# A change to a kernel

A Trainium2 kernel in raw Bass. Each change is traced through the code before it is run; then its result is given, and at the end why.

## The inputs

From the reference program:

~~~python
D_MODEL = 1024
BATCH = 1
SEQ = 512
DEPTH = 2
CTX_LEN = 256
GRID_W = 64
EPS = 1e-6
ROPE_BASE = 10000.0
D_FF = 4 * D_MODEL
GDN_HEADS = 4
GDN_DK = 128
GDN_DV = 128
GDN_CHUNK = 64
CONV_W = 5
MLA_HEADS = 4
MLA_Q_RANK = 256
MLA_KV_RANK = 128
MLA_NOPE = 64
MLA_ROPE = 32
MLA_DV = 64
Q_BLOCK = 128
HG_HEADS = 4
HG_DK = 128
HG_DV = 64
HG_CHUNK = 32
D_MIX = GDN_HEADS * GDN_DV + MLA_HEADS * MLA_DV + HG_HEADS * HG_DV
IN_SIZES = (GDN_HEADS * GDN_DK, GDN_HEADS * GDN_DK, GDN_HEADS * GDN_DV, GDN_HEADS * GDN_DV, 2 * GDN_HEADS, 2 * GDN_HEADS,
            MLA_Q_RANK, MLA_KV_RANK, MLA_ROPE,
            HG_HEADS * HG_DK, HG_HEADS * HG_DK, HG_HEADS * HG_DK, HG_HEADS * HG_DV, HG_HEADS * HG_DV)
D_IN = sum(IN_SIZES)
kernel_name = "hybrid_gdn_mla_hgrn2_dit_block"
F32 = jnp.float32
~~~

The reference program's inputs, by name, type and shape:

~~~text
x: float32 [1, 512, 1024]
c: float32 [1, 1024]
ctx: float32 [1, 256, 1024]
c_ctx: float32 [1024]
w_ada: float32 [2, 1024, 6144]
b_ada: float32 [2, 6144]
norm_mix_pre: float32 [2, 1024]
norm_mix_post: float32 [2, 1024]
norm_mlp_pre: float32 [2, 1024]
norm_mlp_post: float32 [2, 1024]
w_in: float32 [2, 1024, 4528]
w_out: float32 [2, 1024, 1024]
gdn_conv: float32 [2, 5, 1536]
gdn_a_log: float32 [2, 2, 4]
gdn_dt_bias: float32 [2, 2, 4]
gdn_norm: float32 [2, 128]
mla_q_norm: float32 [2, 256]
mla_kv_norm: float32 [2, 128]
mla_w_uq: float32 [2, 256, 384]
mla_w_ukv: float32 [2, 128, 512]
hgrn_lb_logits: float32 [2, 2, 512]
hgrn_norm: float32 [2, 64]
w_mlp1: float32 [2, 1024, 4096]
w_mlp2: float32 [2, 4096, 1024]
~~~

## The kernel

This version passes the check below. Parts that the changes do not touch are left out, as marked.

~~~python
import numpy as np
import concourse.bass as bass
from concourse import mybir
from contextlib import ExitStack
D, SEQ, CTX, DEPTH = 1024, 512, 256, 2
TOK = CTX + SEQ
KB = D // 128
FF = 4 * D
FB = FF // 128
CONV_W = 5
NC = TOK // 128
NCC = CTX // 128
# ... lines 13 to 17 left out
LEVELS = [1, 2, 4, 8, 16, 32, 64]
# ... lines 19 to 23 left out
LOADS = []
for _l in range(DEPTH):
    LOADS += [(_l, "qkv", _i) for _i in range(4)] + [(_l, "ba", 0), (_l, "qkv", 4), (_l, "qkv", 5)]
    LOADS += [(_l, "ada", _i) for _i in range(2 * ADA_GDN)] if _l == 0 else []
    LOADS += [(_l, "gate", _i) for _i in range(2)] + [(_l, "hq", _i) for _i in range(2)] + [(_l, "hf", _i) for _i in range(4)]
    LOADS += [(_l, "hi", 0), (_l, "hgate", 0)]
    LOADS += [(_l, "ada", 2 * ADA_GDN + _i) for _i in range(2 * ADA_HGRN)] if _l == 0 else []
    LOADS += [(_l, "cq", 0), (_l, "ckv", 0), (_l, "uq", 0), (_l, "ukv", 0)] + [(_l, "out", _i) for _i in range(4)]
    for _q in range(4):
        LOADS += [(_l, "mlp1", 4 * _q + _i) for _i in range(4)] + [(_l, "mlp2", 4 * _q + _i) for _i in range(4)]
NSLOT = 3
UNITS = ([("norm0", 0)] + [("qkv", i) for i in range(8)] + [("ba", 0), ("qkv", 8), ("qkv", 9), ("gcum", 0)]
# ... lines 36 to 41 left out
         + [("vt", i) for i in range(NC)] + [("out", i) for i in range(KB)] + [("norm1", 0), ("norm2", 0)]
# ... lines 43 to 46 left out
def number(table, layer, what, i=0):
    return layer * len(table) + table.index((what, i))
# ... lines 49 to 51 left out
def out_number(layer, what, i=0):
    return number(NOT_SUMS, layer, what, i) + 1
def trunk_program(nc, x, ctx, c, c_ctx, w_ada, b_ada, norm_mix_pre, norm_mix_post, norm_mlp_pre, norm_mlp_post,
# ... lines 55 to 60 left out
    with stack:
        def sb(name, shape, dt=f32):
            return stack.enter_context(nc.sbuf_tensor(name, shape, dt))
        def sem(name):
            return stack.enter_context(nc.semaphore(name))
# ... lines 66 to 70 left out
        X = sb("residual", [128, KB, TOK])
        Hm, Hm_r = both("modulated", [128, KB, TOK])
        Y, Y_r = both("mixed", [128, KB, TOK])
        R, R_r = both("region", [128, 8, 4 * TOK])
        ring, ring_r = both("weights", [128, NSLOT, 2048])
# ... lines 76 to 79 left out
        A1, A2, G1, G2 = (sb(n, [128, KB, 2]) for n in ("pre_gain1", "pre_gain2", "post_gain1", "post_gain2"))
        cs = sb("silu_c", [128, KB, 2])
        S = sb("state", [128, 2, 512])
# ... lines 83 to 96 left out
        def tokens(ap, lo=0):
            return ap[:, CTX + lo:CTX + TOK]
# ... lines 99 to 104 left out
        Yf = Y[:, :, :].rearrange("p a b -> p (a b)")
        def square_buffer(what, i, n):
            if what in ("norm0", "norm3"):
                return Y[:, i, :]
            if what in ("norm1", "norm2"):
                return blocks((2 if what == "norm1" else 0) + i // 4)[:, i % 4, :]
            if what == "l2":
                return Y[:, i % 4, :]
            return R[:, 6, TOK * (n % 4):TOK * (n % 4 + 1)]
        def root_buffer(what, r):
            return Y[:, 4 + r % 2, :] if what == "l2" else R[:, 7, TOK * (r % 2):TOK * (r % 2 + 1)]
        zpad = [R[:, 6, i * 776:i * 776 + 774] for i in range(2)]
        cacc = [R[:, 7, i * 776:i * 776 + 770] for i in range(2)]
        Rb = R[:, :, :].rearrange("p a b -> p (a b)").rearrange("p (k t) -> p k t", t=TOK)
# ... lines 119 to 124 stand in the diff
        Csb = vb = [piece(0), piece(1)]
        kbg = kend = [piece(2), piece(3)]
        VN = [piece(4), piece(5)]
        beta, la, g_, gl, eg, egl, kd, bg, nbeta, ng = (gd[:, i, :].rearrange("p (c d h) -> p c d h", c=NC, d=2) for i in range(10))
        def s_of(n):
            return S[:, n % 2, :].rearrange("p (h d) -> p h d", h=H)
        def order(d):
            return list(range(NC)) if d == 0 else list(range(NCC))[::-1] + list(range(NCC, NC))[::-1]
        mask_in = sem("mask_in")
        ada_in = [sem(f"ada_in{i}") for i in range(2 * ADA_FIRST)]
        ada_out, ada_row, ada_tr, ada_read = sem("ada_out"), sem("ada_row"), sem("ada_transposed"), sem("ada_read")
        rows_clear = sem("rows_clear")
        rows1_in, vT1_ready = sem("rows1_in"), sem("vecT1_ready")
        const_in, rows_in, x_in, vec_in, rope_in = sem("const_in"), sem("rows_in"), sem("x_in"), sem("vec_in"), sem("rope_in")
        w_in_s = [sem(f"w_loaded{i}") for i in range(NSLOT)]
        w_used = sem("w_used")
        gemm_out, gemm_evac = sem("gemm_out"), sem("gemm_evac")
        sq_ready, sq_used, rs_ready, rs_used = sem("sq_ready"), sem("sq_used"), sem("rs_ready"), sem("rs_used")
        xT_ready, xT_evac, vT_ready = sem("xT_ready"), sem("xT_evac"), sem("vecT_ready")
        consts_ready, vecs_ready, cs_ready, mods_ready = sem("consts_ready"), sem("vecs_ready"), sem("cs_ready"), sem("mods_ready")
        x_ready, xn_ready, h_ready = sem("x_ready"), sem("xn_ready"), sem("h_ready")
        pads_ready, conv_done, silu_done, l2_done = sem("pads_ready"), sem("conv_done"), sem("silu_done"), sem("l2_done")
        la_a, la_v, la_ready, gs_a, gs_v, gs_ready = (sem(n) for n in ("ba_exps", "ba_sums", "la_ready", "g_split", "g_diff", "g_ready"))
        gmask_ready = sem("gmask_ready")
        p1_out, p1_exp_in, p1_exp, p1_done = (sem(n) for n in ("p1_out", "p1_exponents", "p1_decays", "p1_done"))
        c_out, c_evac, b_out, t_ready = (sem(n) for n in ("c_out", "c_evac", "b_out", "t_ready"))
        kbg_ready, w_out_s, wt_ready, eg_exp, qd_ready = (sem(n) for n in ("kbg_ready", "w_out_s", "wt_ready", "eg_exp", "qd_ready"))
        vb_ready, kend_ready, v_out, vn_ready, u_out, s_ready, o_out, o_evac = (
            sem(n) for n in ("vb_ready", "kend_ready", "v_out", "vn_ready", "u_out", "s_ready", "o_out", "o_evac"))
        f_exp, f_done, k_done, lf_done, b_done = (sem(n) for n in ("f_exp", "f_done", "k_done", "lf_done", "b_done"))
        md_ready, me_ready, m_ready, lv_out, lv_evac, eb_ready, hqd_ready = (
            sem(n) for n in ("md_ready", "me_ready", "m_ready", "lv_out", "lv_evac", "eb_ready", "hqd_ready"))
        hu_out, hs_ready, ho_out, ho_evac, lb_a, lb_v, lb_ready = (
            sem(n) for n in ("hu_out", "hs_ready", "ho_out", "ho_evac", "lb_exps", "lb_diff", "lb_ready"))
        y_ready, cn_ready, rope_done, kr_copied = sem("y_ready"), sem("cn_ready"), sem("rope_done"), sem("kr_copied")
# ... lines 160 to 165 stand in the diff
        block = stack.enter_context(nc.Block())
        def lo_of(l):
            return 0 if l < DEPTH - 1 else CTX
        def chunks_out(l):
            return [ci for ci in range(NC) if ci * 128 >= lo_of(l)]
        def segments(lo):
            return ([(0, CTX, 1)] if lo == 0 else []) + [(CTX, TOK, 0)]
        NU, NSQ = len(UNITS), len(SQUARES)
        def att_steps(l):
            return [(qt, h) for qt in chunks_out(l) for h in range(H)]
        ATT0 = [0, len(att_steps(0)), len(att_steps(0)) + len(att_steps(1))]
# ... lines 177 to 184 left out
        def slot(l, what, i=0):
            return LOADS.index((l, what, i)) % NSLOT
        def weights_used(n):
            l, what, i = LOADS[n]
# ... lines 189 to 194 left out
            return gemm_out, out_number(l, *last)
# ... lines 196 to 206 left out
        MB = [R[:, 6, 0:1536], R[:, 6, 1536:3072], Y[:, 4:6, :].rearrange("p a b -> p (a b)")]
# ... lines 208 to 221 left out
        def _(sp):
# ... lines 223 to 230 left out
            for l in range(DEPTH):
                for n, (_, what, i) in [(n, load) for n, load in enumerate(LOADS) if load[0] == l]:
                    if n >= NSLOT:
                        sp.wait_ge(*weights_used(n - NSLOT))
# ... lines 235 to 255 left out
                    sp.dma_start(ring[:, n % NSLOT, 0:ks * wide].rearrange("p (k n) -> p k n", k=ks),
                                 src.rearrange("(k p) n -> p k n", p=128)).then_inc(w_in_s[n % NSLOT], 16)
# ... lines 258 to 263 left out
        def load_rows(eng, l, arrived_sem):
            for t, at, src in ((0, V_BADA, b_ada[l]), (0, V_MIXPRE, norm_mix_pre[l]), (0, V_MIXPOST, norm_mix_post[l]),
# ... lines 266 to 268 left out
                eng.dma_start(rows[at:at + n, 2 * l + t, :], src.rearrange("(r f) -> r f", f=128)).then_inc(arrived_sem, 16)
# ... lines 270 to 276 left out
        def _(pool):
            count = [0]
            def link(ins):
                count[0] += 1
                ins.then_inc(pool_step, 1)
                pool.wait_ge(pool_step, count[0])
            pool.wait_ge(rows_clear, 1)
            load_rows(pool, 1, rows1_in)
            for l in range(DEPTH):
# ... lines 286 to 330 left out
                for d in range(2):
                    pool.wait_ge(b_done, 2 * l + d + 1)
                    for m in range(16):
                        d3, m3 = divmod(16 * d + m - 3, 16)
                        if d3 >= 0:
                            pool.wait_ge(lv_out, NLV * (2 * l + d3) + NC + 3 * (m3 + 1))
                        wide, at = level(d, m)
                        b = part(HB[d], m).rearrange("p h (n s) -> p h n s", s=wide)
                        nc.gpsimd.tensor_tensor(m_piece(d, m).rearrange("p (h n s) -> p h n s", h=H, s=wide), b,
                                                b[:, :, :, at:at + 1].to_broadcast([128, H, 384 // wide, wide]), ALU.subtract).then_inc(md_ready, 1)
                pool.wait_ge(ho_evac, o_count(l, 1, NC - 1))
                pool.dma_start(R[64:96, 7, 2 * TOK:2 * TOK + 2 * SEQ], k_rope).then_inc(rope_in, 16)
                pool.wait_ge(rope_done, 5 * l + 1)
# ... lines 344 to 349 stand in the diff
            def arrived(l, what, i=0):
                n = LOADS.index((l, what, i))
                pe.wait_ge(w_in_s[n % NSLOT], 16 * (n // NSLOT + 1))
                return ring[:, n % NSLOT, :]
            def free_pair(l, what, i=0):
                n = number(UNITS, l, what, i)
                if n >= 4:
                    pe.wait_ge(gemm_evac, n - 3)
                return pair(n)
            def streams(lo):
                return ([(0, CTX)] if lo == 0 else []) + [(CTX, TOK)]
            def project(dst, w, rhs, ks, m0, m, lo=0, first=True, final=True, h_before=None):
                for k in range(ks):
                    if h_before is not None:
                        pe.wait_ge(h_ready, h_before + k + 1)
                    for a, b in streams(lo):
                        last = mm(dst[0:m, CTX + a:CTX + b], w[:, k, m0:m0 + m], rhs[:, k, a:b],
                                  start=(first and k == 0), stop=(final and k == ks - 1))
                return last
            def gemm(l, what, load, units, rhs, lo=0, wide=256, h_before=None):
                w = arrived(l, what, load)[:, 0:KB * wide].rearrange("p (k n) -> p k n", k=KB)
                for j, u in enumerate(units):
                    dst = free_pair(l, what, u)
                    last = project(dst, w, rhs, KB, 128 * j, 128, lo, h_before=h_before)
                    last.then_inc(gemm_out, 1)
            def sum_squares(l, what, n0, n, mat, lo=0):
                dst = free_pair(l, what, n0)
                first = number(SQUARES, l, what, 0 if n > 1 else n0)
                for k in range(n):
                    pe.wait_ge(sq_ready, first + k + 1)
                    sq = square_buffer(what, k if n > 1 else n0, first + k)
                    for a, b in streams(lo):
                        last = mm(dst[:, CTX + a:CTX + b], mat, sq[:, a:b], start=(k == 0), stop=(k == n - 1))
# ... lines 383 to 398 left out
            def ada_half(g, half, w, dst):
                for k in range(4):
                    last = mm(dst, cs[:, 4 * half + k, :], w[:, k, :], start=(half == 0 and k == 0), stop=(half == 1 and k == 3))
# ... lines 402 to 417 left out
            def ada_finish(p, first):
                g = ADA_FIRST + p // 2
                ada_columns(g, ring[:, LOADS.index((0, "ada", p + 1)) % NSLOT, :], 32 * (g % 2), 4 * (p - first))
            for l in range(DEPTH):
                lo = lo_of(l)
# ... lines 423 to 433 left out
                sum_squares(l, "norm0", 0, KB, ones)
                for i in range(4):
                    gemm(l, "qkv", i, [2 * i, 2 * i + 1], Hm, h_before=16 * l if i == 0 else None)
                dst = free_pair(l, "ba")
                w = arrived(l, "ba")[:, 0:KB * 16].rearrange("p (k n) -> p k n", k=KB)
                for ci in range(NC):
                    for k in range(KB):
                        last = mm(dst[:, 512 + 16 * ci:512 + 16 * ci + 16], Hm[:, k, 128 * ci:128 * ci + 128], w[:, k, :],
                                  start=(k == 0), stop=(k == KB - 1))
                last.then_inc(gemm_out, 1)
                gemm(l, "qkv", 4, [8, 9], Hm)
                pe.wait_ge(la_ready, l + 1)
                dst = free_pair(l, "gcum")
                for i, m in enumerate((tri[0], tri[1], ones)):
                    last = mm(dst[:, 512 + 48 * i:512 + 48 * i + 48], m, gd[:, 1, :], start=True, stop=True)
                last.then_inc(gemm_out, 1)
                for u in range(4):
                    sum_squares(l, "l2", u, 1, ones)
                gemm(l, "qkv", 5, [10, 11], Hm)
# ... lines 453 to 456 left out
                for what, src in (("ktr", kT), ("vtr", vT)):
                    for ci in range(NC):
                        dst = free_pair(l, what, ci)
                        for h in range(H):
                            last = tr(dst[:, 512 + 128 * h:512 + 128 * h + 128], src[:, h, 128 * ci:128 * ci + 128], ident)
                        last.then_inc(gemm_out, 1)
                pe.wait_ge(gs_ready, l + 1)
                pe.wait_ge(gemm_evac, number(UNITS, l, "vtr", NC - 1) + 1)
                for d in range(2):
                    base = NC * (2 * l + d)
                    for ci in range(NC):
# ... lines 468 to 474 left out
                        cc = slice(128 * ci, 128 * ci + 128)
                        for h in range(H):
                            mm(ps[:, G, 128 * h:128 * h + 128], la[:, ci, d, h:h + 1].to_broadcast([128, 128]), tri[d], start=True, stop=True)
                        for h in range(H):
                            mm(ps[:, KK, 128 * h:128 * h + 128], kT[:, h, cc], kT[:, h, cc], start=True, stop=True)
                        for h in range(H):
                            last = mm(ps[:, QK, 128 * h:128 * h + 128], kT[:, h, cc], qT[:, h, cc], start=True, stop=True)
# ... lines 482 to 530 left out
                    for n, ci in enumerate(order(d)):
# ... lines 532 to 549 left out
                        if ci in chunks_out(l):
# ... lines 551 to 553 left out
                            for h in range(H):
# ... lines 555 to 557 left out
                                last = mm(o, VN[n % 2][:, h, :], att[:, ci, h, :], start=(n == 0), stop=True)
# ... lines 559 to 563 left out
                for i in range(2):
                    gemm(l, "gate", i, [2 * i, 2 * i + 1], Hm, lo)
                for u in range(4):
                    sum_squares(l, "grms", u, 1, ones, lo)
                for i in range(2):
                    gemm(l, "hq", i, [2 * i, 2 * i + 1], Hm)
                for i in range(4):
                    gemm(l, "hf", i, [2 * i, 2 * i + 1], Hm)
                w = arrived(l, "hi").rearrange("p (k n) -> p k n", k=KB)
                for ci in range(NC):
                    dst = free_pair(l, "hi", ci)
                    for k in range(KB):
                        last = mm(dst[:, 512:768], Hm[:, k, 128 * ci:128 * ci + 128], w[:, k, :], start=(k == 0), stop=(k == KB - 1))
                    last.then_inc(gemm_out, 1)
                gemm(l, "hgate", 0, [0, 1], Hm, lo)
                pe.wait_ge(gemm_evac, number(UNITS, l, "hgate", 1) + 1)
                for d in range(2):
# ... lines 581 to 585 left out
                    for m in range(-2, 16):
# ... lines 587 to 591 left out
                        for ci in range(3 * (m % 2), 3 * (m % 2) + 3):
                            cc, mc = slice(128 * ci, 128 * ci + 128), slice(128 * (ci % 3), 128 * (ci % 3) + 128)
                            if bank >= 6:
                                pe.wait_ge(lv_evac, lvb + bank - 5)
                            for h in range(H):
                                o = ps[:, bank % 6, 128 * h:128 * h + 128]
                                if m < 0:
                                    last = mm(o, HK[d][:, h, cc], HQ[:, h, cc], start=True, stop=True)
                                elif m < 14:
                                    last = mm(o, M[:, h, mc], M[:, h, mc], start=True, stop=True)
# ... lines 602 to 607 left out
                    for n, ci in enumerate(order(d)):
                        U, O = n % 2, 2 + n % 2
                        sbase = (NC - 1) * (2 * l + d)
                        if n < NC - 1:
                            if n >= 2:
                                pe.wait_ge(hs_ready, sbase + n - 1)
                            for h in range(H):
                                last = mm(ps[:, U, 64 * h:64 * h + 64], KE[:, ci, h, :], HV[:, ci, 64 * h:64 * h + 64], start=True, stop=True)
                            last.then_inc(hu_out, 1)
                        if ci in chunks_out(l):
# ... lines 618 to 622 left out
                            for h in range(H):
                                p0, c0 = 64 * (h % 2), 128 * (h // 2)
                                o = ps[p0:p0 + 64, O, c0:c0 + 128]
                                if n:
                                    mm(o, S[:, (n - 1) % 2, 64 * h:64 * h + 64], HK[d][:, h, 128 * ci:128 * ci + 128], start=True, stop=False)
                                last = mm(o, HV[:, ci, 64 * h:64 * h + 64], HATT[:, ci, h, :], start=(n == 0), stop=True)
# ... lines 629 to 635 left out
                gemm(l, "cq", 0, [0, 1], Hm)
                w = arrived(l, "ckv")[:, 0:KB * 160].rearrange("p (k n) -> p k n", k=KB)
                project(free_pair(l, "ckv"), w, Hm, KB, 0, 128).then_inc(gemm_out, 1)
                project(free_pair(l, "kr"), w, Hm, KB, 64, 96).then_inc(gemm_out, 1)
                sum_squares(l, "cqsum", 0, 2, ones)
                sum_squares(l, "ckvsum", 0, 1, ones)
                dst = free_pair(l, "krrot")
                pe.wait_ge(gemm_evac, number(UNITS, l, "kr") + 1)
                mm(dst[0:96, 512:1024], rotp[0:96, 0:96], KR0[0:96, CTX:TOK], start=True, stop=True).then_inc(gemm_out, 1)
                pe.wait_ge(cn_ready, 3 * l + 3)
                w = arrived(l, "uq")[:, 0:768].rearrange("p (k n) -> p k n", k=2)
                for h in range(H):
                    last = project(free_pair(l, "uq", h), w, CQ, 2, 96 * h, 96)
                    last.then_inc(gemm_out, 1)
                for h in range(H):
                    dst = free_pair(l, "qrot", h)
                    pe.wait_ge(gemm_evac, number(UNITS, l, "uq", h) + 1)
                    mm(dst[0:96, 512:1024], rotp[0:96, 0:96], QH[0:96, h, CTX:TOK], start=True, stop=True).then_inc(gemm_out, 1)
                w = arrived(l, "ukv")[:, 0:512].rearrange("p (k n) -> p k n", k=1)
                for h in range(H):
                    project(free_pair(l, "uk", h), w, CKV.unsqueeze(1), 1, 128 * h, 64).then_inc(gemm_out, 1)
                wv = arrived(l, "ukv")[:, 0:512].rearrange("p (h n) -> p h n", h=H)
                for ci in range(NC):
                    dst = free_pair(l, "vt", ci)
                    mm(dst[:, 512:768].rearrange("p (h n) -> p h n", h=H), CKV[:, 128 * ci:128 * ci + 128], wv[:, :, 64:128],
                       start=True, stop=True).then_inc(gemm_out, 1)
                pe.wait_ge(gemm_evac, number(UNITS, l, "vt", NC - 1) + 1)
                pe.wait_ge(rope_done, 5 * (l + 1))
                pe.wait_ge(kr_copied, l + 1)
                steps = att_steps(l)
                def scores(i):
                    qt, h = steps[i]
                    a = ATT0[l] + i
# ... lines 669 to 671 left out
                    for s0, s1 in ([(0, CTX)] if qt < NCC else [(0, CTX), (CTX, TOK)]):
                        last = mm(dst[:, CTX + s0:CTX + s1], QH[0:96, h, 128 * qt:128 * qt + 128], KH[0:96, h, s0:s1], start=True, stop=True)
                    last.then_inc(sc_out, 1)
                def output(i):
                    qt, h = steps[i]
                    a, nk, p0 = ATT0[l] + i, (NCC if qt < NCC else NC), 64 * (h % 2)
                    pe.wait_ge(pt_ready, a + 1)
                    if i >= 2:
                        pe.wait_ge(pv_evac, a - 1)
                    for ck in range(nk):
                        last = mm(ps[p0:p0 + 64, 6 + i % 2, 0:128], VT[:, ck, 64 * h:64 * h + 64], PT[i % 2][:, 128 * ck:128 * ck + 128],
                                  start=(ck == 0), stop=(ck == nk - 1))
                    last.then_inc(pv_out, 1)
                scores(0)
                scores(1)
                for i, (qt, h) in enumerate(steps):
                    a, nk = ATT0[l] + i, (NCC if qt < NCC else NC)
# ... lines 689 to 691 left out
                    if i >= 1:
                        pe.wait_ge(pt_ready, a)
                    dst = ps[:, 4:6, :].rearrange("p a b -> p (a b)")
                    for ck in range(nk):
                        last = tr(dst[:, CTX + 128 * ck:CTX + 128 * ck + 128], P_[i % 2][:, 128 * ck:128 * ck + 128], ident)
                    last.then_inc(pt_out, 1)
                    if i >= 1:
                        output(i - 1)
                output(len(steps) - 1)
# ... lines 701 to 707 stand in the diff
                    what, i = mlp_load(j)
                    pe.wait_ge(w_low_ready, 32 * l + j + 1)
                    high = w_high[j % 2].rearrange("p (k n) -> p k n", k=KB)
                    low = ring_r[:, slot(l, what, i), :].rearrange("p (k n) -> p k n", k=KB)
                    for u in (2 * i, 2 * i + 1):
                        dst = free_pair(l, what, u)
                        m = slice(128 * (u % 2), 128 * (u % 2) + 128)
                        for k in range(KB):
# ... lines 716 to 719 left out
                            r_high, r_low = (Y_r[:, k, :], Hm_r[:, k, :]) if what == "mlp1" else (hid_high[:, k, :], hid_low[:, k, :])
                            for w, r in ((high, r_low), (high, r_high), (low, r_high)):
                                for a, b in streams(lo):
                                    last = mm(dst[:, CTX + a:CTX + b], w[:, k, m], r[:, a:b],
                                              start=(k == 0 and r is r_low), stop=(k == KB - 1 and w is low))
                        last.then_inc(gemm_out, 1)
                sum_squares(l, "norm3", 0, KB, ones, lo)
            pe.wait_ge(x_ready, 16 * DEPTH)
            for i in range(2 * SEQ // 128):
                if i >= 4:
                    pe.wait_ge(out_evac, i - 3)
                t0 = CTX + 128 * (i // 2)
# ... lines 732 to 735 left out
        def _(act):
            af = nc.scalar.activation
            count = [0]
            def link(ins):
                count[0] += 1
                ins.then_inc(act_step, 1)
                act.wait_ge(act_step, count[0])
            def finished(l, what, i=0):
                act.wait_ge(gemm_out, out_number(l, what, i))
# ... lines 745 to 755 left out
            def roots_used(n):
# ... lines 757 to 764 left out
                if what in ("grms", "hrms"):
                    return y_ready, 6 * l + i + 1 + (4 if what == "hrms" else 0)
                return cn_ready, 3 * l + (2 if what == "cqsum" else 3)
            def inverse_root(l, what, i, width, n, lo=0, bias=None):
                first = number(SQUARES, l, what, i)
                act.wait_ge(sq_used, first + n)
                r, u = number(ROOTS, l, what, i), number(UNITS, l, what, i)
                if r >= 2:
                    act.wait_ge(*roots_used(r - 2))
                o = root_buffer(what, r)[:, lo:]
# ... lines 775 to 780 stand in the diff
                if j >= 2:
                    act.wait_ge(*weights_used(LOADS.index((l, *mlp_load(j - 2)))))
                af(w_high[j % 2], ring[:, n % NSLOT, :], ACT.Copy).then_inc(w_high_ready, 1)
            def take_and_square(l, what, norm, lo):
# ... lines 785 to 790 stand in the diff
                        act.wait_ge(gemm_evac, number(UNITS, l, what, b - 1) + 1)
                        square(l, norm, b - 1, Hm[:, b - 1, lo:], lo)
            def modulate(l, w, A, B):
                for b in range(KB):
                    act.wait_ge(xn_ready, 8 * (2 * l + w) + b + 1)
                    for a, e, s in segments(0 if w == 0 else lo_of(l)):
                        if w == 1:
                            af(Y_r[:, b, a:e], Hm[:, b, a:e], ACT.Identity, bias=B[:, b, s:s + 1], scale=A[:, b, s:s + 1])
# ... lines 799 to 802 left out
            for i in range(2 * NC):
                act.wait_ge(xT_ready, i + 1)
                af(X[:, 4 * (i % 2):4 * (i % 2) + 4, 128 * (i // 2):128 * (i // 2) + 128],
                   ps[:, i % 4, :].rearrange("p (b t) -> p b t", b=4), ACT.Copy).then_inc(xT_evac, 1)
# ... lines 807 to 812 left out
            def ada_rows(g, row, q, bank):
                act.wait_ge(ada_out, g + 1)
                af(row[q:q + 2, 0:512], ps[q:q + 2, bank, :], ACT.Copy).then_inc(ada_row, 1)
            def ada_point(p, first):
                if p % 2 == 0 and p > first:
                    g = ADA_FIRST + p // 2 - 1
                    ada_rows(g, ring[:, LOADS.index((0, "ada", p - 1)) % NSLOT, :], 32 * (g % 2), 6)
# ... lines 820 to 822 left out
            for l in range(DEPTH):
                lo = lo_of(l)
                for b in range(KB):
# ... lines 826 to 828 left out
                inverse_root(l, "norm0", 0, D, KB)
                modulate(l, 0, A1, mods[:, l, 0:8, :])
                act.wait_ge(pads_ready, l + 1)
                def padded(u):
# ... lines 833 to 835 left out
                    af(zpad[u % 2][:, 2:2 + CTX], z[:, CTX:2 * CTX], ACT.Copy)
                    copied(l, "qkv", u, af(zpad[u % 2][:, CTX + 4:TOK + 4], z[:, 2 * CTX:CTX + TOK], ACT.Copy))
                def silu(u):
                    act.wait_ge(conv_done, 12 * l + u + 1)
                    dst = (qT, kT, vT)[u // 4][:, u % 4, :]
                    af(dst[:, 0:CTX], cacc[u % 2][:, 0:CTX], ACT.Silu, bias=zero_col)
                    af(dst[:, CTX:TOK], cacc[u % 2][:, CTX + 2:TOK + 2], ACT.Silu, bias=zero_col).then_inc(silu_done, 1)
# ... lines 843 to 846 left out
                copied(l, "ba", 0, af(ba[:, :, :], finished(l, "ba")[:, 512:608].rearrange("p (c n) -> p c n", c=NC), ACT.Copy))
# ... lines 848 to 852 left out
                link(af(gd[:, 6, :], gd[:, 9, :], ACT.Abs, bias=zero_col))
                link(af(gd[:, 6, :], gd[:, 6, :], ACT.Exp, bias=zero_col, scale=-1.0))
                link(af(gd[:, 6, :], gd[:, 6, :], ACT.Ln, bias=one_col))
# ... lines 856 to 863 left out
                copied(l, "gcum", 0, af(S[:, 0, 0:144], finished(l, "gcum")[:, 512:656], ACT.Copy))
# ... lines 865 to 877 left out
                for what, dst in (("ktr", ktok), ("vtr", vtok)):
                    for ci in range(NC):
                        src = finished(l, what, ci)[:, 512:1024].rearrange("p (h d) -> p h d", h=H)
                        copied(l, what, ci, af(dst[:, ci], src, ACT.Copy))
                for d in range(2):
# ... lines 883 to 890 left out
                    for j in range(6 * NC):
# ... lines 892 to 894 left out
                        af(Csb[j % 2], ps[:, j % 2, :].rearrange("p (h d) -> p h d", h=H), ACT.Copy).then_inc(c_evac, 1)
                    for ci in range(NC):
# ... lines 897 to 899 left out
                        af(N_[:, ci], ps[:, W, :].rearrange("p (h d) -> p h d", h=H), ACT.Copy, scale=-1.0).then_inc(wt_ready, 1)
                    for n in range(NC):
# ... lines 902 to 904 left out
                        af(VN[n % 2], ps[:, n % 2, :].rearrange("p (h d) -> p h d", h=H), ACT.Copy).then_inc(vn_ready, 1)
# ... lines 906 to 910 left out
                for u in range(4):
                    square(l, "grms", u, Y[:, u, lo:], lo)
                for u in range(4):
                    inverse_root(l, "grms", u, 128, 1, lo)
                for u in range(4):
                    copied(l, "hq", u, af(HQ[:, u, :], tokens(finished(l, "hq", u)), ACT.Copy, scale=128 ** -0.5))
                for u in range(4):
                    copied(l, "hf", u, af(HK[0][:, u, :], tokens(finished(l, "hf", u)), ACT.Copy))
                act.wait_ge(gemm_evac, number(UNITS, l, "hf", 3) + 1)
                af(HB[0], HK[0], ACT.Exp, bias=zero_col, scale=-1.0).then_inc(f_exp, 1)
                for u in range(4, 8):
                    copied(l, "hf", u, af(HK[1][:, u - 4, :], tokens(finished(l, "hf", u)), ACT.Copy))
# ... lines 923 to 925 left out
                act.wait_ge(y_ready, 6 * l + 4)
                af(HB[1], HK[1], ACT.Exp, bias=zero_col, scale=-1.0).then_inc(f_exp, 1)
                for ci in range(NC):
                    copied(l, "hi", ci, af(HV[:, ci, :], finished(l, "hi", ci)[:, 512:768], ACT.Copy))
# ... lines 930 to 933 left out
                for d in range(2):
                    for m in range(16):
                        act.wait_ge(md_ready, 16 * (2 * l + d) + m + 1)
                        M, wide = m_piece(d, m), level(d, m)[0]
                        if m < 14:
                            v = M.rearrange("p (n e s) -> p n e s", e=2, s=wide // 2)
                            low = -1.0 if d == 0 else 1.0
                            af(v[:, :, 0, :], v[:, :, 0, :], ACT.Exp, bias=zero_col, scale=low)
                            af(v[:, :, 1, :], v[:, :, 1, :], ACT.Exp, bias=zero_col, scale=-low).then_inc(me_ready, 1)
# ... lines 943 to 947 left out
                    link(af(ebl[:, :, :], b4[:, :, :, 127 if d == 0 else 0], ACT.Exp, bias=zero_col))
# ... lines 949 to 952 left out
                for u in range(2):
                    square(l, "hrms", u, Y[:, 6 + u, lo:], lo)
                for u in range(2):
                    inverse_root(l, "hrms", u, 64, 1, lo)
                act.wait_ge(y_ready, 6 * l + 6)
                for u in range(2):
                    copied(l, "cq", u, af(CQ[:, u, :], tokens(finished(l, "cq", u)), ACT.Copy))
                copied(l, "ckv", 0, af(CKV, tokens(finished(l, "ckv")), ACT.Copy))
                copied(l, "kr", 0, af(KR0[0:96], tokens(finished(l, "kr"))[0:96], ACT.Copy))
# ... lines 962 to 965 left out
                inverse_root(l, "cqsum", 0, 256, 2)
                inverse_root(l, "ckvsum", 0, 128, 1)
                copied(l, "krrot", 0, af(KROT[0:96], finished(l, "krrot")[0:96, 512:1024], ACT.Copy))
                for h in range(H):
                    copied(l, "uq", h, af(QH[0:96, h, :], tokens(finished(l, "uq", h))[0:96], ACT.Copy))
                for h in range(H):
                    copied(l, "qrot", h, af(ROT[0:96, h, 0:SEQ], finished(l, "qrot", h)[0:96, 512:1024], ACT.Copy))
                for h in range(H):
# ... lines 974 to 979 stand in the diff
                def probabilities(i):
                    a = ATT0[l] + i
                    act.wait_ge(mx_ready, a + 1)
                    if i >= 2:
                        act.wait_ge(pt_out, a - 1)
                    s = ps[:, 2 * (i % 2):2 * (i % 2) + 2, :].rearrange("p a b -> p (a b)")
                    af(P_[i % 2][:, 0:keys_of(i)], s[:, CTX:CTX + keys_of(i)], ACT.Exp, bias=sm[:, i % 2:i % 2 + 1], scale=96 ** -0.5,
                       accum_out=sm[:, 2 + i % 2:3 + i % 2]).then_inc(pe_ready, 1)
                def take_output(i):
                    qt, h = steps[i]
                    a, p0 = ATT0[l] + i, 64 * (h % 2)
                    act.wait_ge(pv_out, a + 1)
                    af(Y[p0:p0 + 64, 4 + h // 2, 128 * qt:128 * qt + 128], ps[p0:p0 + 64, 6 + i % 2, 0:128], ACT.Copy).then_inc(pv_evac, 1)
                probabilities(0)
                for i in range(len(steps)):
                    a = ATT0[l] + i
                    if i + 1 < len(steps):
                        probabilities(i + 1)
                    act.wait_ge(pt_out, a + 1)
                    if i >= 2:
                        act.wait_ge(pv_out, a - 1)
                    t = ps[:, 4:6, :].rearrange("p a b -> p (a b)")
                    af(PT[i % 2][:, 0:keys_of(i)], t[:, CTX:CTX + keys_of(i)], ACT.Copy).then_inc(pt_ready, 1)
# ... lines 1003 to 1008 stand in the diff
                for b in range(KB):
                    act.wait_ge(x_ready, 16 * l + b + 1)
                    square(l, "norm2", b, X[:, b, lo:], lo)
                inverse_root(l, "norm2", 0, D, KB, lo)
                modulate(l, 1, A2, mods[:, l, 24:32, :])
                for j in range(32):
                    what, i = mlp_load(j)
                    for u in (2 * i, 2 * i + 1):
# ... lines 1017 to 1019 left out
                        elif u < 8:
                            copied(l, what, u, af(total[:, b, lo:], src, ACT.Copy))
                        else:
                            if u >= 10:
                                act.wait_ge(sum_ready, 24 * l + u - 9)
                            copied(l, what, u, af(partial[:, b % 2, lo:], src, ACT.Copy))
# ... lines 1026 to 1034 left out
                inverse_root(l, "norm3", 0, D, KB, lo)
        @block.vector
        def _(dve):
            v = nc.vector
            count = [0]
            def link(ins):
                count[0] += 1
                ins.then_inc(dve_step, 1)
                dve.wait_ge(dve_step, count[0])
# ... lines 1044 to 1049 left out
            def norm_input(l, what, lo):
                rs = roots(l, what)
                for b in range(KB):
                    v.tensor_tensor(Hm[:, b, lo:], X[:, b, lo:], rs[:, lo:], ALU.mult).then_inc(xn_ready, 1)
            def low_part(l, j):
                at = slot(l, *mlp_load(j))
                dve.wait_ge(w_high_ready, 32 * l + j + 1)
                v.tensor_tensor(ring_r[:, at, :], ring[:, at, :], w_high[j % 2], ALU.subtract).then_inc(w_low_ready, 1)
            def add_normed(l, what, lo, G):
                rs = roots(l, what)
                for b in range(KB):
                    link(v.tensor_tensor(Hm[:, b, lo:], Hm[:, b, lo:], rs[:, lo:], ALU.mult))
# ... lines 1062 to 1076 left out
            link(v.tensor_tensor(lbt[:, 2, :], l0, l1, ALU.max))
            link(v.tensor_tensor(lbt[:, 0, :], l0, lbt[:, 2, :], ALU.subtract))
            v.tensor_tensor(lbt[:, 1, :], l1, lbt[:, 2, :], ALU.subtract).then_inc(lb_v, 1)
# ... lines 1080 to 1082 left out
            link(v.tensor_tensor(lbt[:, 2, :], lbt[:, 0, :], lbt[:, 1, :], ALU.add))
            link(v.reciprocal(lbt[:, 2, :], lbt[:, 2, :]))
            link(v.tensor_tensor(lb[:, 1, 0, :], lbt[:, 1, :], lbt[:, 2, :], ALU.mult))
            link(v.tensor_tensor(lb[:, 1, 1, :], lbt[:, 0, :], lbt[:, 2, :], ALU.mult))
            def add_bias(l, b0, b1, columns):
                link(v.tensor_tensor(mods[:, l, b0:b1, :], columns.rearrange("p (b s) -> p b s", s=2),
                                     vecs[:, 2 * l, b0:b1].unsqueeze(2).to_broadcast([128, b1 - b0, 2]), ALU.add))
            for l in range(DEPTH):
                lo = lo_of(l)
                def gain(dst, b0, at, plus_one):
                    g = vecs[:, 2 * l, at:at + 8].unsqueeze(2).to_broadcast([128, 8, 2])
# ... lines 1094 to 1101 left out
                for i in range(2):
                    v.memset(zpad[i][:, 0:2], 0.0)
                    v.memset(zpad[i][:, CTX + 2:CTX + 4], 0.0)
                    last = v.memset(zpad[i][:, TOK + 4:TOK + 6], 0.0)
                last.then_inc(pads_ready, 1)
                def convolve(u):
# ... lines 1108 to 1110 left out
                    for j in range(CONV_W):
                        w = vecs[:, 2 * l + 1, V_CONV + 12 * j + u:V_CONV + 12 * j + u + 1]
                        z = zpad[u % 2][:, j:j + 770]
                        if j == 0:
                            link(v.tensor_scalar(cacc[u % 2], z, w, None, ALU.mult))
                        elif j < CONV_W - 1:
                            link(v.scalar_tensor_tensor(cacc[u % 2], z, w, cacc[u % 2], ALU.mult, ALU.add))
# ... lines 1118 to 1131 left out
                link(v.tensor_scalar(gd[:, 0, :], gd[:, 0, :], 1.0, None, ALU.add))
                link(v.reciprocal(gd[:, 0, :], gd[:, 0, :]))
                link(v.scalar_tensor_tensor(gd[:, 6, :], gd[:, 9, :], 0.0, gd[:, 6, :], ALU.max, ALU.add))
# ... lines 1135 to 1141 left out
                link(v.tensor_copy(gd[:, 3, :], S[:, 0, 96:144]))
                v.tensor_scalar(gd[:, 8, :], gd[:, 0, :], -1.0, None, ALU.mult)
                v.tensor_scalar(gd[:, 9, :], gd[:, 2, :], -1.0, None, ALU.mult)
                v.tensor_tensor(gd[:, 6, :], gd[:, 3, :], gd[:, 2, :], ALU.subtract).then_inc(gs_v, 1)
# ... lines 1146 to 1153 left out
                for d in range(2):
# ... lines 1155 to 1189 left out
                    for n, ci in enumerate(order(d)):
# ... lines 1191 to 1201 left out
                        if ci in chunks_out(l):
                            dve.wait_ge(o_out, o_count(l, d, n))
                            O = ps[:, 4 + n % 2, :].rearrange("p (h d) -> p h d", h=H)
                            y = Y[:, 0:4, 128 * ci:128 * ci + 128]
# ... lines 1206 to 1209 left out
                def gated(what, u, y, gain, gate):
                    rs = roots(l, what, u)
                    link(v.tensor_tensor(y, y, rs[:, lo:], ALU.mult))
                    v.scalar_tensor_tensor(y, y, gain, gate, ALU.mult, ALU.mult).then_inc(y_ready, 1)
# ... lines 1214 to 1220 left out
                link(gain(G2, 40, V_MLPPOST, False))
                dve.wait_ge(gemm_evac, number(UNITS, l, "gate", 3) + 1)
                for u in range(4):
                    gated("grms", u, Y[:, u, lo:], vecs[:, 2 * l + 1, V_GN:V_GN + 1], GT[:, u, lo:])
                for d in range(2):
                    dve.wait_ge(f_exp, 2 * l + d + 1)
                    link(v.tensor_scalar(HB[d], HB[d], 1.0, None, ALU.add))
                    link(v.reciprocal(HB[d], HB[d]))
# ... lines 1229 to 1231 left out
                    link(last)
# ... lines 1233 to 1241 left out
                def queries_keys(d, m):
# ... lines 1243 to 1245 left out
                    if m < 14:
                        m5 = m_piece(d, m).rearrange("p (h n e s) -> p h n e s", h=H, e=2, s=wide // 2)
                        k5, q5 = (z.rearrange("p h (n e s) -> p h n e s", e=2, s=wide // 2) for z in (kk, qq))
                        low, high = (k5, q5) if d == 0 else (q5, k5)
                        v.tensor_tensor(m5[:, :, :, 0, :], m5[:, :, :, 0, :], low[:, :, :, 0, :], ALU.mult)
                        v.tensor_tensor(m5[:, :, :, 1, :], m5[:, :, :, 1, :], high[:, :, :, 1, :], ALU.mult).then_inc(m_ready, 1)
# ... lines 1252 to 1256 left out
                for d in range(2):
# ... lines 1258 to 1283 left out
                    for n, ci in enumerate(order(d)):
                        if n < NC - 1:
# ... lines 1286 to 1290 left out
                            else:
# ... lines 1292 to 1294 left out
                                for h in range(H):
                                    e = slice(64 * h, 64 * h + 64)
                                    last = v.scalar_tensor_tensor(S[:, n % 2, e], S[:, (n - 1) % 2, e], ebl[:, h, ci:ci + 1], U[:, e], ALU.mult, ALU.add)
                                last.then_inc(hs_ready, 1)
                        if ci in chunks_out(l):
                            dve.wait_ge(ho_out, o_count(l, d, n))
                            O = ps[:, 2 + n % 2, 0:256].rearrange("p (b t) -> p b t", b=2)
                            y = Y[:, 6:8, 128 * ci:128 * ci + 128]
# ... lines 1303 to 1310 left out
                for u in range(2):
                    gated("hrms", u, Y[:, 6 + u, lo:], vecs[:, 2 * l + 1, V_HN:V_HN + 1], HGT[:, u, lo:])
# ... lines 1313 to 1319 left out
                def rotate(dst, src, rot):
                    link(v.tensor_tensor(rot, rot, sin, ALU.mult))
                    link(v.tensor_tensor(dst, src, cos, ALU.mult))
                    v.tensor_tensor(dst, dst, rot, ALU.add).then_inc(rope_done, 1)
                dve.wait_ge(gemm_evac, number(UNITS, l, "krrot") + 1)
                v.tensor_copy(KR[64:96, 0:CTX], KR0[64:96, 0:CTX])
                rotate(KR[64:96, CTX:TOK], KR0[64:96, CTX:TOK], KROT[64:96])
                for h in range(H):
                    dve.wait_ge(gemm_evac, number(UNITS, l, "qrot", h) + 1)
                    q = QH[64:96, h, CTX:TOK]
                    rotate(q, q, ROT[64:96, h, 0:SEQ])
                steps = att_steps(l)
                def maximum(i):
                    a = ATT0[l] + i
                    nk = CTX if steps[i][0] < NCC else TOK
                    dve.wait_ge(sc_out, a + 1)
                    s = ps[:, 2 * (i % 2):2 * (i % 2) + 2, :].rearrange("p a b -> p (a b)")
                    link(v.reduce_max(sm[:, 4 + i % 2:5 + i % 2], s[:, CTX:CTX + nk], axis=AX.X))
                    v.tensor_scalar(sm[:, i % 2:i % 2 + 1], sm[:, 4 + i % 2:5 + i % 2], -(96 ** -0.5), None, ALU.mult).then_inc(mx_ready, 1)
                maximum(0)
                for i in range(len(steps)):
                    a = ATT0[l] + i
                    nk = CTX if steps[i][0] < NCC else TOK
                    if i + 1 < len(steps):
                        maximum(i + 1)
                    dve.wait_ge(pe_ready, a + 1)
# ... lines 1346 to 1351 stand in the diff
                rs = roots(l, "norm2")
                for b in range(KB + 2):
                    if b < KB:
                        v.tensor_tensor(Hm[:, b, lo:], X[:, b, lo:], rs[:, lo:], ALU.mult).then_inc(xn_ready, 1)
                    if b >= 2:
                        dve.wait_ge(h_ready, 8 * (2 * l + 1) + b - 1)
                        v.tensor_tensor(Hm_r[:, b - 2, lo:], Hm[:, b - 2, lo:], Y_r[:, b - 2, lo:], ALU.subtract).then_inc(h_low_ready, 1)
                low_part(l, 1)
                for j in range(32):
                    what, i = mlp_load(j)
                    for u in (2 * i, 2 * i + 1):
# ... lines 1363 to 1366 left out
                        if what == "mlp1":
                            z = hid[:, b, lo:]
                            v.tensor_tensor(hid_high[:, b, lo:], z, z, ALU.mult)
                            link(v.tensor_tensor(z, z, z, ALU.mult))
                            v.tensor_tensor(hid_low[:, b, lo:], z, hid_high[:, b, lo:], ALU.subtract).then_inc(hid_ready, 1)
# ... lines 1372 to 1384 left out
def constants():
# ... lines 1386 to 1393 left out
    low = [((p // (2 * s) == f // (2 * s)) & ((p // s) % 2 == 1) & ((f // s) % 2 == 0)) for s in LEVELS]
    k_mask = np.stack(low + [m.T for m in low] + [p == f], axis=1).astype(np.float32).reshape(128, -1)
# ... lines 1396 to 1416 left out
~~~

## The check

Each version is built for the chip and then run in the instruction-level simulator with its race detector on. The run must end, and the outputs must be finite and agree with the reference within bounds. A version can fail by a data race, a semaphore race, a deadlock, NaN or inf, wrong values, a read of memory that it has not written, or a refusal by the build. The simulator fills memory that was never written with NaN and refuses most reads of bytes that still belong to an earlier tile. The race detector takes semaphore waits and drains, with what follows from them, as order. Queue order serves between TensorE's matmuls and transposes, except in the row-tile case below; on another engine it does not order a compute instruction's write after an earlier compute instruction's read, whatever the distance. It also counts as data races, when nothing orders them, two engines on one PSUM bank and 32-partition quadrant, reads included; two matmuls from different row tiles of one tiling mode into one bank and quadrant; and two Pool instructions in which different Q7 cores both read or both write the same 16 partitions, the cores being counted from each operand's start partition. A wait on an engine's compute instruction covers its earlier compute instructions. Most reads of SBUF or PSUM bytes last written under another tensor's name are refused, padding included.

## Change 1, to the kernel above

~~~diff
--- before.py
+++ after.py
@@ -119,6 +119,8 @@
         Rb_r = R_r[:, :, :].rearrange("p a b -> p (a b)").rearrange("p (k t) -> p k t", t=TOK)
         hid_high, hid, hid_low = Rb_r[:, 0:8, :], Rb[:, 8:16, :], Rb_r[:, 8:16, :]
         w_high = [R_r[:, :, :].rearrange("p a b -> p (a b)")[:, 16 * TOK + 2048 * i:16 * TOK + 2048 * (i + 1)] for i in range(2)]
+        y_high = [Rb_r[:, b, :] for b in (24, 25, 26, 27, 0, 1, 22, 23)]
+        out_w_high = [R_r[:, 7, 0:2048], w_high[1], w_high[0], w_high[1]]
         partial, total = Rb[:, 22:24, :], Rb[:, 24:32, :]
         def piece(i):
             return Yf[:, 4 * TOK + 512 * i:4 * TOK + 512 * (i + 1)].rearrange("p (h d) -> p h d", h=H)
@@ -160,6 +162,8 @@
         sc_out, mx_ready, pe_ready, p_ready, pt_out, pt_ready, pv_out, pv_evac = (
             sem(n) for n in ("sc_out", "mx_ready", "p_exp", "p_ready", "pt_out", "pt_ready", "pv_out", "pv_evac"))
         out_ready, out_tr, out_evac, hid_ready = sem("out_ready"), sem("out_tr"), sem("out_evac"), sem("hid_ready")
+        out_high_ready, out_low_ready, y_parts_early, y_parts_late = (
+            sem(n) for n in ("out_high_ready", "out_low_ready", "y_parts_early", "y_parts_late"))
         w_high_ready, w_low_ready, h_low_ready, sum_ready = (
             sem(n) for n in ("w_high_ready", "w_low_ready", "h_low_ready", "sum_ready"))
         dve_step, act_step, pool_step = sem("dve_step"), sem("act_step"), sem("pool_step")
@@ -344,6 +348,17 @@
                 for h in range(H):
                     ins = nc.gpsimd.tensor_copy(KH[64:96, h, :], KR[64:96, :])
                 ins.then_inc(kr_copied, 1)
+                lo = lo_of(l)
+                pool.wait_ge(kr_copied, l + 1)
+                pool.wait_ge(rope_done, 5 * (l + 1))
+                pool.wait_ge(y_ready, 6 * (l + 1))
+                for b in (0, 1, 2, 3, 6, 7):
+                    link(nc.gpsimd.tensor_copy(y_high[b][:, lo:], Y[:, b, lo:]))
+                    nc.gpsimd.tensor_tensor(Y_r[:, b, lo:], Y[:, b, lo:], y_high[b][:, lo:], ALU.subtract).then_inc(y_parts_early, 1)
+                    if b == 0:
+                        pool.wait_ge(out_high_ready, 4 * l + 1)
+                        at = slot(l, "out", 0)
+                        nc.gpsimd.tensor_tensor(ring_r[:, at, :], ring[:, at, :], out_w_high[0], ALU.subtract).then_inc(y_parts_early, 1)
         @block.tensor
         def _(pe):
             mm, tr = nc.tensor.matmul, nc.tensor.transpose
@@ -701,7 +716,23 @@
                 pe.wait_ge(pv_evac, ATT0[l + 1])
                 pe.wait_ge(y_ready, 6 * (l + 1))
                 for i in range(4):
-                    gemm(l, "out", i, [2 * i, 2 * i + 1], Y, lo)
+                    if i == 0:
+                        pe.wait_ge(y_parts_early, 7 * (l + 1))
+                    else:
+                        pe.wait_ge(out_low_ready, 3 * l + i)
+                    high, low = (z.rearrange("p (k n) -> p k n", k=KB) for z in (out_w_high[i], ring_r[:, slot(l, "out", i), :]))
+                    for u in (2 * i, 2 * i + 1):
+                        dst = free_pair(l, "out", u)
+                        m = slice(128 * (u % 2), 128 * (u % 2) + 128)
+                        for k in (0, 1, 2, 3, 6, 7, 4, 5):
+                            if u == 0 and k in (4, 5):
+                                pe.wait_ge(y_parts_late, 2 * l + k - 3)
+                            for w, part_of in ((high, "low"), (high, "high"), (low, "high")):
+                                r = Y_r[:, k, :] if part_of == "low" else y_high[k]
+                                for a, b in streams(lo):
+                                    last = mm(dst[:, CTX + a:CTX + b], w[:, k, m], r[:, a:b],
+                                              start=(k == 0 and part_of == "low"), stop=(k == 5 and w is low))
+                        last.then_inc(gemm_out, 1)
                 sum_squares(l, "norm1", 0, KB, ones, lo)
                 sum_squares(l, "norm2", 0, KB, ones, lo)
                 for j in range(32):
@@ -775,6 +806,10 @@
                 copied(l, what, i, af(o, tokens(pair(u), lo), ACT.Ln, bias=eps_col, scale=1.0 / width))
                 act.wait_ge(gemm_evac, u + 1)
                 af(o, o, ACT.Exp, bias=zero_col if bias is None else bias, scale=-0.5).then_inc(rs_ready, 1)
+            def out_high_part(l, i):
+                n = LOADS.index((l, "out", i))
+                act.wait_ge(w_in_s[n % NSLOT], 16 * (n // NSLOT + 1))
+                af(out_w_high[i], ring[:, n % NSLOT, :], ACT.Copy).then_inc(out_high_ready, 1)
             def high_part(l, j):
                 n = LOADS.index((l, *mlp_load(j)))
                 act.wait_ge(w_in_s[n % NSLOT], 16 * (n // NSLOT + 1))
@@ -785,6 +820,8 @@
                 for b in range(KB + 1):
                     if b < KB:
                         copied(l, what, b, af(Hm[:, b, lo:], tokens(finished(l, what, b), lo), ACT.Copy))
+                    if what == "out" and b in (0, 3):
+                        out_high_part(l, 2 if b == 0 else 3)
                     if b == KB - 2:
                         high_part(l, 0)
                     if b:
@@ -974,6 +1011,8 @@
                     copied(l, "uk", h, af(KH[0:64, h, :], tokens(finished(l, "uk", h))[0:64], ACT.Copy))
                 for ci in range(NC):
                     copied(l, "vt", ci, af(VT[:, ci, :], finished(l, "vt", ci)[:, 512:768], ACT.Copy))
+                act.wait_ge(rope_done, 5 * (l + 1))
+                out_high_part(l, 0)
                 steps = att_steps(l)
                 def keys_of(i):
                     return CTX if steps[i][0] < NCC else TOK
@@ -1003,6 +1042,9 @@
                     if i:
                         take_output(i - 1)
                 take_output(len(steps) - 1)
+                act.wait_ge(pt_ready, ATT0[l + 1])
+                act.wait_ge(pv_out, ATT0[l + 1])
+                out_high_part(l, 1)
                 take_and_square(l, "out", "norm1", lo)
                 inverse_root(l, "norm1", 0, D, KB, lo)
                 high_part(l, 1)
@@ -1346,6 +1388,14 @@
                     link(v.reciprocal(sm[:, 6 + i % 2:7 + i % 2], sm[:, 2 + i % 2:3 + i % 2]))
                     p = P_[i % 2][:, 0:nk]
                     v.tensor_scalar(p, p, sm[:, 6 + i % 2:7 + i % 2], None, ALU.mult).then_inc(p_ready, 1)
+                dve.wait_ge(pv_evac, ATT0[l + 1])
+                for b in (4, 5):
+                    link(v.tensor_copy(y_high[b][:, lo:], Y[:, b, lo:]))
+                    v.tensor_tensor(Y_r[:, b, lo:], Y[:, b, lo:], y_high[b][:, lo:], ALU.subtract).then_inc(y_parts_late, 1)
+                for i in (1, 2, 3):
+                    at = slot(l, "out", i)
+                    dve.wait_ge(out_high_ready, 4 * l + i + 1)
+                    v.tensor_tensor(ring_r[:, at, :], ring[:, at, :], out_w_high[i], ALU.subtract).then_inc(out_low_ready, 1)
                 low_part(l, 0)
                 add_normed(l, "norm1", lo, G1)
                 dve.wait_ge(x_ready, 16 * l + 8)
~~~

### Trace

1. Hunks in order.
 - Views: `y_high` names region blocks 24–27, 0, 1, 22, 23. `out_w_high` names `R_r[:, 7, 0:2048]`, `w_high[1]`, `w_high[0]`, `w_high[1]`.
 - Four new semaphores.
 - Pool: splits Y blocks 0–3, 6, 7 into high and low, and makes the low half of the first `out` weight chunk in `ring_r`.
 - PE: the `out` product becomes three passes per k, with k order 0,1,2,3,6,7,4,5.
 - ACT: adds `out_high_part`, called for chunk 0 before attention, 1 after it, 2 at b=0 and 3 at b=3.
 - DVE: splits Y blocks 4 and 5 and makes low weight halves 1–3.

2. Region geometry. R holds 8·3072 = 24576 elements, or 32 blocks of 768. `w_high[0]` is 12288–14335 (blocks 16 to 18.67) and `w_high[1]` is 14336–16383 (to 21.33). Blocks 22, 23 are 16896–18431, blocks 24–27 are row 6, and `out_w_high[0]` is 21504–23551. The new high parts do not meet each other, except for the deliberate reuse of `w_high[1]`. Nothing new is allocated.

3. Does `out_w_high[0]` overwrite live data in row 7? The rope table sits at `R[64:96, 7, 1536:2560]`, so columns 1536–2047 overlap, and the roots occupy columns 0–1535. ACT first waits `rope_done >= 5*(l+1)`. DVE makes five rope increments per layer, one for the key and four for the queries, and the fifth is its last read of cos and sin. The `cqsum` and `ckvsum` roots feed `cn_ready`, which PE needs before `uq` and so before `qrot`. The wait covers them too.

4. Do Pool's writes to blocks 24–27 hit squares that PE still reads? `square_buffer` gives row 6 to `cqsum` and `ckvsum`. PE sums both before `krrot`, which precedes the last `rope_done`. The gate products end at `y_ready` 6(l+1), with 4 + 2 increments per layer. Pool waits for both. The homes of `CKV`, `VT`, `KR`, `QH` and `PT` are in left-out lines, so blocks 22, 23 cannot be checked against `CKV`, which PE reads for `vt` after the rope work.

5. Pool neighbours. The KH copies start at partition 64 and the new operations start at 0, so different Q7 cores would read and write partitions 64–95. The Trainium skill's GPSIMD page says consecutive Pool instructions are no barrier between cores. `pool.wait_ge(kr_copied, l + 1)` stands between them, and the signalling instruction is the last copy. After that every operand starts at partition 0.

6. Pool's in-place split: the copy reads `Y[:, b]` and is linked, and only then does the subtraction write `Y_r[:, b]` over it. The read-then-write pair is closed by `pool_step`. The subtraction reads what the linked copy wrote. The next b touches other bytes. All operands are in SBUF, as GPSIMD requires, and low parts are written through the `_r` view as in `low_part`.

7. Counts for `y_parts_early`: six blocks plus one ring operation make 7, and PE waits 7(l+1), so 7 and then 14. The increments come from one engine. The ring operation waits `out_high_ready >= 4*l+1`, ACT's first of four per layer. That ACT step precedes attention and waits only for DVE's rope work and a load. Load `out` 0 reuses the slot of `ckv`, three loads back, which PE has passed. No cycle forms.

8. ACT chunk 1 writes `w_high[1]` after `pt_ready` and `pv_out` reach `ATT0[l+1]`. ACT signals `pt_ready` itself in its loop, and PE's final `output` then gives `pv_out`. By then PE has finished every transpose and value product, whatever attention buffer lay there, and DVE's scaling of P preceded the transposes. Closed.

9. Chunk 2 writes `w_high[0]` after `copied(l, "out", 0)`, when attention is finished. Chunk 3 rewrites `w_high[1]` at b=3. `finished` for unit 3 means PE has completed u=2 and 3, all readers of chunk 1. DVE's read of the same bytes came before `out_low_ready` 3l+1, on which PE waited. Reuse is ordered.

10. `high_part(l, 0)` at b=6 overwrites `w_high[0]`. Unit 6 complete implies units 4 and 5 complete, the only readers of chunk 2, with DVE's low 2 before them. `high_part(l, 1)` comes after the norm1 root, hence after unit 7. Both are safe.

11. Ring slots. `out` 3 shares the slot of `out` 0, and SP waits for the `gemm_out` of unit 1. At that count PE has read the low half, which Pool wrote before `y_parts_early`. ACT asks for load 3 only after unit 3, so the load is issuable. `out` 2 takes the slot of `ukv`, released by `vt` before attention. The removed `arrived` waits are replaced through ACT's `w_in_s` wait, then `out_high_ready`, then `out_low_ready` or `y_parts_early`.

12. Could the new loop deadlock? PE unit 0 needs late parts 2l+1 and 2l+2. DVE makes them after `pv_evac`, before any wait on the new weights. Unit 2 needs low 1, then `out_high_ready` 4l+2, which ACT issues before `take_and_square`. Unit 4 needs low 2 and ACT past unit 0. Unit 6 needs low 3 and ACT past unit 3. Each leads backwards only. DVE's `low_part(l, 0)` then waits for b=6, after low 3 exists.

13. DVE blocks 4 and 5 go to region blocks 0 and 1. `pv_evac` at `ATT0[l+1]` means every score and value product is finished, so attention operands there are dead. The linked copy precedes the in-place subtraction. Later, the norm2 squares write there only after `x_ready`, which needs the `out` result. The norm1 squares call `blocks(2)` and `blocks(3)`, whose helper is left out; as rows 2 and 3 these would be blocks 8–15, clear of the parts.

14. PE arithmetic. The first pass at k=0 uses the low activation with start, and the last pass at k=5 with `w is low` has stop; 5 is last in the order. Each stream is its own bank: dst columns 256–511 and 512–1023. The sum is high·low + high·high + low·high. In layer 1 `lo` is 256, streams give 256–768, and Pool and DVE fill exactly `lo:`. No unwritten column is read.

15. Did rows 6 and 7 gain a hazard in the next layer? PE consumed all Pool results before `out` finished, and every later writer follows a wait on that result, so the pads and conv buffers are ordered. The norm1 root in blocks 28, 29 waits `sq_used`, after PE's last `out` matmul.

16. Forecast: no printed line yields a race, a cycle or a wrong sum. The riskiest access is Pool's early write to blocks 22 and 23. The printed closing lines are the `rope_done` and `y_ready` waits, though a tenant read later by `vt` or attention would lie in unseen lines. A smaller risk is the builder's view of Pool writing rounded operands. A pass is the likeliest result, with a data race next.

Verdict before the run: it passes the check (chance of passing: 76 in 100).

### Result

The version passed the check.

## Why change 1 passed

A near version failed with a data race:

~~~text
RaceCondition: Serialization hazard (Pool instruction with Q7 core 0 reading SBUF partitions 64-79 then Pool instruction with Q7 core 4 reading SBUF partitions 64-79): the earlier instruction is Pool instruction #128 and engine Pool is only synchronized with Pool instructions through #123 when the current instruction issues; two Q7 cores both reading, or both writing, the same 16 SBUF partitions at the same time can corrupt data and hang the Pool engine (seen on trn2 hardware). Make the Pool engine wait for the earlier instruction's completion before it issues the current one.
Earlier instruction:
[cut]
~~~

From that version to this one:

~~~diff
--- before.py
+++ after.py
@@ -350,4 +350,5 @@
                 ins.then_inc(kr_copied, 1)
                 lo = lo_of(l)
+                pool.wait_ge(kr_copied, l + 1)
                 pool.wait_ge(rope_done, 5 * (l + 1))
                 pool.wait_ge(y_ready, 6 * (l + 1))
~~~

The easiest place to break was the join between the key copies and the new Pool splits. `nc.gpsimd.tensor_copy(KH[64:96, h, :], KR[64:96, :])` starts at partition 64, so core 0 handles partitions 64–79. `nc.gpsimd.tensor_copy(y_high[b][:, lo:], Y[:, b, lo:])` starts at partition 0, so core 4 handles the same 64–79. Both read there, and both write there, although the tensors differ.

The deciding rule is in the message: two Q7 cores must not both read, or both write, the same 16 partitions at once. It says this was seen on trn2 hardware. The Trainium skill's GPSIMD page adds that consecutive Pool instructions are no barrier between cores.

The line that keeps order is `pool.wait_ge(kr_copied, l + 1)`. The last of the four copies carries the increment, and a wait on it covers the earlier ones. The near version lacked only this line. Its waits on `rope_done` and `y_ready` concern DVE work and say nothing about the copies. Its message has Pool synchronized through #123 while #128 is still open; #128 is likely one of the KH copies, and the later instruction likely the first Y copy. After the join every new Pool operand starts at partition 0, so each core keeps its own 16 partitions.

The trace in hindsight. The forecast was right. Step 5 decided it: it compared start partition 64 with start 0, named partitions 64–95, and closed on the `kr_copied` wait whose removal produced the near version's race. Steps 4, 11 and 13 rested partly on left-out lines: the homes of `CKV`, `VT` and the attention buffers, the body of `weights_used`, and the `blocks` helper. The pass settles for the checker the doubt in steps 4 and 16 about blocks 22 and 23. Step 16 ranked that doubt as the riskiest access, although the near version's run shows the join of step 5 breaking.

To carry over. When Pool work starting at partition 0 is appended after Pool instructions starting at another partition, map each Q7 core to its partitions for both and look between them for a wait that covers the earlier instruction's completion, or an explicit drain. A wait on another engine supplies it only if that engine's work waited, directly or through other engines, for the earlier Pool instruction's completion, which the work behind `rope_done` and `y_ready` does not.
